# A change to a kernel

A Trainium2 kernel in raw Bass. Each change is traced through the code before it is run; then its result is given, and at the end why.

## The inputs

From the reference program:

~~~python
D_MODEL = 1024
BATCH = 1
SEQ = 1024
DEPTH = 1
HEAD_DIM = 64
Q_BLOCK = 128
NSA_HEADS = 8
NSA_KV = 1
NSA_GROUP = NSA_HEADS // NSA_KV
CMP_STRIDE = 16
CMP_LEN = 2 * CMP_STRIDE
CMP_HID = 256
SEL_BLOCK = 64
SEL_TOPK = 8
NSA_WINDOW = 512
SB_HEADS = 4
SWA_HEADS = 4
SWA_KV = 2
SWA_GROUP = SWA_HEADS // SWA_KV
SWA_WINDOW = 128
N_EXPERTS = 16
N_GROUPS = 4
EXPERTS_PER_GROUP = N_EXPERTS // N_GROUPS
TOP_K = 2
D_EXPERT = D_MODEL // 2
MOE_BLOCK = 512
N_BRANCH = 3
EPS = 1e-6
NEG = -1e30
BIG = 1e30
A_WIDTH = NSA_HEADS * HEAD_DIM
B_WIDTH = SB_HEADS * HEAD_DIM
C_WIDTH = SWA_HEADS * HEAD_DIM
IN_WIDTHS = (A_WIDTH, 6 * NSA_KV * HEAD_DIM, 3 * NSA_HEADS, 3 * B_WIDTH, C_WIDTH, 2 * SWA_KV * HEAD_DIM, N_BRANCH * D_MODEL)
N_IN = sum(IN_WIDTHS)
kernel_name = "hybrid_nsa_stickbreak_swa_moe"
f32 = jnp.float32
_drawn_inputs = setup_inputs
def setup_inputs(seed: int = 0) -> dict:
    key = jax.random.key(seed)
    ks = jax.random.split(key, 27)
    nrm = lambda k, shape, s: jax.random.normal(k, shape, f32) * s
    L, D, HD = DEPTH, D_MODEL, HEAD_DIM
    return {
        "x": nrm(ks[0], (BATCH, SEQ, D), 1.0),
        "c": nrm(ks[1], (BATCH, D), 1.0),
        "w_ada": nrm(ks[2], (L, D, 6 * D), 0.5 * D ** -0.5),
        "b_ada": nrm(ks[3], (L, 6 * D), 0.02),
        "g_norm_mix": 1.0 + nrm(ks[4], (L, D), 0.02),
        "g_norm_moe": 1.0 + nrm(ks[5], (L, D), 0.02),
        "w_in": nrm(ks[6], (L, D, N_IN), D ** -0.5),
        "cmp_pe_k": nrm(ks[7], (L, CMP_LEN, HD), 0.02),
        "cmp_w1_k": nrm(ks[8], (L, CMP_LEN * HD, CMP_HID), (CMP_LEN * HD) ** -0.5),
        "cmp_w2_k": nrm(ks[9], (L, CMP_HID, HD), CMP_HID ** -0.5),
        "cmp_pe_v": nrm(ks[10], (L, CMP_LEN, HD), 0.02),
        "cmp_w1_v": nrm(ks[11], (L, CMP_LEN * HD, CMP_HID), (CMP_LEN * HD) ** -0.5),
        "cmp_w2_v": nrm(ks[12], (L, CMP_HID, HD), CMP_HID ** -0.5),
        "nsa_q_gain": 1.0 + nrm(ks[13], (L, HD), 0.02),
        "nsa_k_gain": 1.0 + nrm(ks[14], (L, 3, HD), 0.02),
        "swa_q_gain": 1.0 + nrm(ks[15], (L, HD), 0.02),
        "swa_k_gain": 1.0 + nrm(ks[16], (L, HD), 0.02),
        "swa_sinks": nrm(ks[17], (L, SWA_HEADS), 1.0),
        "w_branch_a": nrm(ks[18], (L, A_WIDTH, D), A_WIDTH ** -0.5),
        "w_branch_b": nrm(ks[19], (L, B_WIDTH, D), B_WIDTH ** -0.5),
        "w_branch_c": nrm(ks[20], (L, C_WIDTH, D), C_WIDTH ** -0.5),
        "w_out": nrm(ks[21], (L, D, D), D ** -0.5),
        "w_router": nrm(ks[22], (D, N_EXPERTS), D ** -0.5),
        "router_bias": nrm(ks[23], (N_EXPERTS,), 0.01),
        "w_exp_gate": nrm(ks[24], (L, N_EXPERTS, D, D_EXPERT), D ** -0.5),
        "w_exp_up": nrm(ks[25], (L, N_EXPERTS, D, D_EXPERT), D ** -0.5),
        "w_exp_down": nrm(ks[26], (L, N_EXPERTS, D_EXPERT, D), D_EXPERT ** -0.5),
    }
def setup_inputs(seed=0):
    import zlib
    import numpy as np
    out = dict(_drawn_inputs(seed))
    spreads = {}
    factors = {'g_norm_mix': 6.001,
     'g_norm_moe': 2.734,
     'cmp_pe_k': 8.0,
     'cmp_w2_k': 2.855,
     'cmp_pe_v': 8.0,
     'nsa_q_gain': 8.0,
     'nsa_k_gain': 8.0,
     'swa_q_gain': 6.429,
     'swa_k_gain': 6.577,
     'swa_sinks': 187.451}
    for name, (base, spread) in spreads.items():
        noise = np.random.default_rng([zlib.crc32(name.encode()), seed]).standard_normal(out[name].shape)
        drawn = base * np.exp(spread * noise) if base else spread * noise
        out[name] = __import__('jax').numpy.asarray(drawn.astype(out[name].dtype))
    for name, factor in factors.items():
        out[name] = (out[name] * factor).astype(out[name].dtype)
    return out
~~~

## The kernel

This version passes the check below. Parts that the changes do not touch are left out, as marked.

~~~python
from contextlib import ExitStack
import numpy as np
import concourse.bass as bass
from concourse import mybir
ALU = mybir.AluOpType
ACT = mybir.ActivationFunctionType
AX = mybir.AxisListType
F32 = mybir.dt.float32
F32R = mybir.dt.float32r
BF16 = mybir.dt.bfloat16
I32 = mybir.dt.int32
U32 = mybir.dt.uint32
P = 128
BANK = 512
HD = 64
EPS = 1e-6
MASKED = -1e30
NSA_H, SB_H, SWA_H = 8, 4, 4
CMP_STRIDE, CMP_LEN, CMP_HID = 16, 32, 256
SEL_BLOCK, SEL_TOPK, NSA_WINDOW = 64, 8, 512
N_GROUPS = 4
ROW_POS, ROW_SEL, AUG = 64, 96, 112
GELU_C = 1.5957691216057308
FORCE, TAKEN, TAKEN_MIN = 1e30, 3e30, 2.5e30
SLOT = 4096
# ... lines 26 to 32 left out
        self.eng, self.sem, self.n = eng, sem, 0
# ... lines 34 to 38 left out
def hybrid_trunk(nc, x, c, w_ada, b_ada, g_norm_mix, g_norm_moe, w_in, cmp_pe_k, cmp_w1_k, cmp_w2_k, cmp_pe_v,
                 cmp_w1_v, cmp_w2_v, nsa_q_gain, nsa_k_gain, swa_q_gain, swa_k_gain, swa_sinks, w_branch_a,
                 w_branch_b, w_branch_c, w_out, w_router, router_bias, w_exp_gate, w_exp_up, w_exp_down, out):
    _, T, D = x.shape
    NT, NK = T // P, D // P
    NE, DE = w_exp_gate.shape[1], w_exp_gate.shape[3]
    A_W, B_W, C_W = NSA_H * HD, SB_H * HD, SWA_H * HD
    NC = T // CMP_STRIDE - 1
# ... lines 47 to 54 left out
    x2d = x.rearrange("b t d -> (b t) d")
    out2d = out.rearrange("b t d -> (b t) d")
# ... lines 57 to 59 left out
    with ctx:
        def sb(name, shape, dt=F32):
            return ctx.enter_context(nc.sbuf_tensor(name, shape, dt))
# ... lines 63 to 66 left out
        def sem(name):
            return ctx.enter_context(nc.semaphore(name))
        arena = [twice(f"arena{i}", [P, 2 * SLOT]) for i in range(3)]
        def part_of(i, a=0, b=SLOT, r=0):
            return arena[i // 2][r][:, i % 2 * SLOT + a:i % 2 * SLOT + b]
# ... lines 72 to 84 left out
        bc, bc_r = twice("bc", [P, 8 * T])
        qbT, kbT, qcT, kcT = (bc[:, 2 * T * i:2 * T * (i + 1)].rearrange("p (g t) -> p g t", g=2) for i in range(4))
        ga_bc, gm_bc = sb("ga_bc", [P, D]), sb("gm_bc", [P, D])
# ... lines 88 to 90 left out
        swa_bias = sb("swa_bias", [P, SWA_H, 2 * P])
# ... lines 92 to 104 left out
        psum = ctx.enter_context(nc.psum_tensor("psum", [P, 8, BANK], F32))
# ... lines 106 to 224 left out
        before = None
# ... lines 226 to 251 left out
                s["T"].append(slots[tile0]["cmp"])
# ... lines 253 to 331 left out
        GATE_BANK = psum[:, 3, :]
        gate_w = [part_of(0, i * NK * P, (i + 1) * NK * P).rearrange("p (k n) -> p k n", k=NK) for i in range(3)]
        z_stage = [part_of(0, 3 * NK * P + i * BANK, 3 * NK * P + (i + 1) * BANK) for i in range(2)]
        gate_in, branch_in = [sem(f"gate_in{i}") for i in range(3)], [sem(f"branch_in{i}") for i in range(2)]
        g_full, z_ok = sem("g_full"), sem("z_ok")
        z_out, z_in = [sem("z_out0"), sem("z_out1")], [sem("z_in0"), sem("z_in1")]
# ... lines 338 to 340 left out
        def branch_w(m):
            a = m % 4 * NK * P
            return part_of(4 + m // 4, a, a + NK * P).rearrange("p (k n) -> p k n", k=NK)
        def z_group(m):
            return part_of(2 + m % 2, 0, 6 * BANK)
        oT = heads[:, :].rearrange("p (n k t) -> p n k t", n=NT, k=NK)
        yT = bc[:, :].rearrange("p (k t) -> p k t", k=NK)
        x1 = heads[:, :].rearrange("p (n d) -> p n d", n=NT)
        gated = kv[:, 2 * BANK:3 * BANK]
        xr = [kv[:, (2 + i) * D:(3 + i) * D] for i in range(2)]
# ... lines 351 to 361 stand in the diff
            "out_full", "x1_ok", "x1_sq", "x1_rstd", "xn2_ok", "xn2_out", "xn2T_full", "h2T_act", "h2T_dve", "rt_full"))
        wr_in = sem("wr_in")
        mod_rows, mod_rows_act, x1_out = sem("mod_rows"), sem("mod_rows_act"), sem("x1_out")
        a2_bc, b2_bc = kv[:, 0:D], kv[:, D:2 * D]
        route = [kv[:, i * P:(i + 1) * P] for i in range(12)]
        r3 = [r.rearrange("p (n e) -> p n e", n=NT) for r in route]
        iota_e, iota_m = sb("iota_e", [P, NE]), sb("iota_m", [P, NT])
        chosen = sb("chosen", [P, P], BF16)
        ones_b, before_b = sb("ones_b", [P, P], BF16), sb("before_b", [P, P], BF16)
# ... lines 371 to 385 stand in the diff
        def w_raw(e, i):
            return part_of(3 * (e % 2) + i)
# ... lines 388 to 404 stand in the diff
        @block.sync
        def _(sp):
# ... lines 407 to 417 left out
            for n in range(2):
                sp.dma_start(xt[n], x2d[n * P:(n + 1) * P, :]).then_inc(x_in[n], 16)
            for i in ORDER[0:5]:
                load(i)
            for n in range(2, NT):
                sp.dma_start(xt[n], x2d[n * P:(n + 1) * P, :]).then_inc(x_in[n], 16)
# ... lines 424 to 436 left out
            for g in range(N_GATE):
                sp.wait_ge(z_ok, g + 1)
# ... lines 439 to 446 stand in the diff
                                 ).then_inc(branch_in[m // 4], 16)
            for i in range(2):
# ... lines 449 to 452 left out
            sp.wait_ge(t_full, n_g)
            sp.wait_ge(pv_done, n_v)
# ... lines 455 to 460 stand in the diff
            def load_expert(e, i):
                w = (wge, wue, wde)[i]
                sp.dma_start(as_k(w_raw(e, i), i), w[e]).then_inc(expert_w[3 * (e % 2) + i], 16)
            sp.wait_ge(mix_done, 3 * 2 * NK)
            for i in range(3):
                load_expert(1, i)
            load_expert(0, 2)
# ... lines 468 to 481 stand in the diff
            sp.wait_ge(dest_ok, 1)
            for e in range(2, NE):
                b_next = sp.value_load(plan_i[0:1, NE + e - 1:NE + e], min_val=1, max_val=N_BLK - 1)
                for i, read in enumerate((gate_full, up_full, y_full)):
# ... lines 486 to 500 stand in the diff
            one(pool.memset(ident[:, :], 0.0))
            one(pool.affine_select(out=ident[:, :], in_=ident[:, :], compare_op=ALU.not_equal, fill=1.0, base=0,
                                   pattern=[[-1, P]], channel_multiplier=1))
            one(pool.tensor_copy(identb[:, :], ident[:, :]))
            one(pool.memset(gain[ROW_POS:ROW_SEL, 0:1], 8.0))
            one(pool.memset(ones_f[:, :], 1.0))
# ... lines 507 to 513 left out
            pool.dma_start(ga_bc[:, :], b_ada[0, 2 * D:3 * D].partition_broadcast(P)).then_inc(gain_in, 16)
            pool.dma_start(gm_bias, b_ada[0, 5 * D:6 * D].partition_broadcast(P)).then_inc(gain_in, 16)
# ... lines 516 to 539 left out
            for t, base, step, mult in ((tri_causal, 0, -1, 1), (tri_low, -1, 1, -1), (tri_strict, -1, -1, 1)):
                one(pool.memset(t[:, :], 0.0))
                one(pool.affine_select(out=t[:, :], in_=t[:, :], compare_op=ALU.is_ge, fill=MASKED, base=base,
                                       pattern=[[step, P]], channel_multiplier=mult))
            one(pool.memset(stair[:, :], 0.0))
            one(pool.affine_select(out=stair[:, :], in_=stair[:, :], compare_op=ALU.is_ge, fill=MASKED,
                                   base=16 * 56 - (CMP_LEN - 1), pattern=[[-CMP_STRIDE, 120]], channel_multiplier=1))
            one(pool.iota(swa_bias[:, 0, :], pattern=[[-1, 2 * P]], base=P, channel_multiplier=1,
                          allow_small_or_imprecise_dtypes=True))
# ... lines 549 to 555 left out
            for k in (kwinT, kslcT):
                pos = k[ROW_POS:ROW_SEL, :]
                one(pool.iota(pos, pattern=[[1, T]], base=0, channel_multiplier=0, allow_small_or_imprecise_dtypes=True))
                one(pool.affine_select(out=pos, in_=pos, compare_op=ALU.is_equal, fill=0.0, base=0,
                                       pattern=[[0, T]], channel_multiplier=1))
            blocks = kslcT[ROW_SEL:AUG, :]
            one(pool.memset(blocks, 1.0))
            one(pool.affine_select(out=blocks, in_=blocks, compare_op=ALU.is_ge, fill=0.0, base=0,
                                   pattern=[[1, T]], channel_multiplier=-SEL_BLOCK))
            one(pool.affine_select(out=blocks, in_=blocks, compare_op=ALU.is_ge, fill=0.0, base=SEL_BLOCK - 1,
                                   pattern=[[-1, T]], channel_multiplier=SEL_BLOCK))
            cend = kcmpT[ROW_POS:ROW_SEL, :]
            one(pool.iota(cend, pattern=[[CMP_STRIDE, NC + 1]], base=CMP_LEN - 1, channel_multiplier=0,
                          allow_small_or_imprecise_dtypes=True))
            one(pool.affine_select(out=cend, in_=cend, compare_op=ALU.is_equal, fill=0.0, base=0,
                                   pattern=[[0, NC + 1]], channel_multiplier=1))
            one(pool.iota(force[:, :, :], pattern=[[-2, NT], [1, NSEL]], base=0, channel_multiplier=0,
                          allow_small_or_imprecise_dtypes=True))
            pool.iota(stp[:, 30:31], pattern=[[0, 1]], base=0, channel_multiplier=1,
                      allow_small_or_imprecise_dtypes=True).then_inc(tables, 1)
# ... lines 576 to 581 left out
            for m, r in enumerate(rides):
# ... lines 583 to 585 left out
                    pool.wait_ge(sb_arg, m)
                pool.tensor_scalar(zl[:, 0:w], zs[:, 0:w], 40.0, 0.0, ALU.subtract, ALU.max).then_inc(sb_sp, 1)
            one(pool.iota(iota_e[:, :], pattern=[[1, NE]], base=0, channel_multiplier=0,
# ... lines 589 to 632 stand in the diff
            act.wait_ge(rowsT, 1)
            act.wait_ge(cond_ok, 1)
            act.activation(cond[:, :], cols[:, 0:NK], ACT.Exp, scale=-1.0).then_inc(cond_e, 1)
# ... lines 636 to 709 left out
            for q, s in enumerate(slots):
                u = s["unit"]
                if u:
# ... lines 713 to 717 left out
                    col = {"win": 0, "slc": NSA_H, "swa": 2 * NSA_H}[k] + u["h"]
# ... lines 719 to 722 left out
                    act.activation(prob[q % 2][:, 0:w], src, ACT.Exp, bias=negm[:, q % 4:q % 4 + 1],
                                   accum_out=den[:, u["n"] % 2, col:col + 1]).then_inc(p_ok, 1)
# ... lines 725 to 741 left out
                if r:
# ... lines 743 to 745 left out
                    act.activation(zs[:, 0:w], score_buf(r)[:, 0:w], ACT.Copy).then_inc(sb_z, 1)
                g, ks = gate_steps(q)
                if NK - 1 in ks:
# ... lines 749 to 751 left out
                    act.activation(z_stage[g % 2], GATE_BANK, ACT.Copy).then_inc(z_ok, 1)
# ... lines 753 to 755 left out
            act.wait_ge(mix_done, 3 * 2 * NK)
            act.wait_ge(y_ok, 4 * NK)
            act.wait_ge(mod_rows, 1)
            act.activation(a2_bc.rearrange("p (a d) -> p a d", a=2), psum[:, 4:6, :], ACT.Copy).then_inc(mod_rows_act, 1)
            for n in range(NT + 1):
                if n < NT:
# ... lines 762 to 764 left out
                    act.activation(xr[n % 2], x1[:, n, :], ACT.Square, accum_out=st[:, SSX:SSX + 1]).then_inc(x1_sq, 1)
                if n:
                    act.wait_ge(xn2T_full, n)
                    act.activation(h2T[:, 4:8, :], psum[:, 5, :].rearrange("p (k t) -> p k t", k=4),
                                   ACT.Copy).then_inc(h2T_act, 1)
            act.wait_ge(rt_full, NT)
            act.activation(route[0], psum[:, 6, 0:P], ACT.Sigmoid).then_inc(score_ok, 1)
            def expert_weights_hi(e, b_e):
                for i, read in enumerate((gate_full, up_full, y_full)):
# ... lines 774 to 776 left out
                    for c in range(2):
                        cs = slice(c * SLOT // 2, (c + 1) * SLOT // 2)
                        act.activation(ew_hi[i][:, cs], w_raw(e, i)[:, cs], ACT.Copy).then_inc(w_hi_ok, 1)
            def expert_tokens_hi():
                for h in range(2):
# ... lines 782 to 801 stand in the diff
                if e:
                    expert_weights_hi(e, b_e)
                with act.Fori(b_e, b_next) as j:
                    expert_out_act(j)
                    act.wait_ge(gate_full, j + 2)
                    act.activation(silu_g, psum[:, 0, :], ACT.Silu).then_inc(silu_ok, 1)
                    act.wait_ge(aT_full, j * 2 + 1)
                    act.activation(aT_hi[:, 0:2, :], psum[:, 4, 0:2 * P].rearrange("p (k t) -> p k t", k=2),
                                   ACT.Copy).then_inc(aT_hi_ok, 1)
                    act.wait_ge(aT_full, j * 2 + 2)
                    act.activation(aT_hi[:, 2:4, :], psum[:, 7, 0:2 * P].rearrange("p (k t) -> p k t", k=2),
                                   ACT.Copy).then_inc(aT_hi_ok, 1)
# ... lines 814 to 822 stand in the diff
            dve.wait_ge(rowsT, 1)
            own(dve.tensor_copy(peT[:, :], psum[:, 7, P:P + CMP_LEN]))
            dve.tensor_copy(cols[:, :], psum[:, 7, 0:9 * NK]).then_inc(cond_ok, 1)
# ... lines 826 to 1115 left out
            for n in range(NT + 1):
                if n < NT:
                    dve.wait_ge(out_full, n + 1)
                    dve.wait_ge(xr_in[n % 2], 16 * (n // 2 + 1))
                    if n:
                        dve.wait_ge(xn2_ok, n)
# ... lines 1122 to 1124 left out
                    dve.tensor_tensor(x1[:, n, :], x1[:, n, :], xr[n % 2], ALU.add).then_inc(x1_ok, 1)
# ... lines 1126 to 1128 left out
                if n < NT:
# ... lines 1130 to 1135 left out
                    dve.tensor_tensor(xn2, xn2, b2_bc, ALU.add).then_inc(xn2_ok, 1)
            score, val, t_a, oh1, oh2, t_b = r3[0], r3[1], r3[2], r3[3], r3[4], r3[5]
            dve.wait_ge(routing_tables, 1)
            dve.wait_ge(wr_in, 32)
            dve.wait_ge(score_ok, 1)
# ... lines 1141 to 1155 left out
            def first_best(dst, src, tmp_, mx, w):
# ... lines 1157 to 1161 left out
                own(dve.tensor_tensor(dst, tmp_, b3(mx, w), ALU.is_equal))
            first_best(g3[4], g3[0], g3[1], red[0], N_GROUPS)
            own(dve.tensor_scalar(g_[4], g_[4], -MASKED, MASKED, ALU.mult, ALU.add))
            own(dve.tensor_tensor(v4, v4, g_[4].unsqueeze(2).to_broadcast([P, NG8, NE // N_GROUPS]), ALU.add))
            first_best(oh1, val, t_a, red[0], NE)
            own(dve.scalar_tensor_tensor(val, oh1, 2 * MASKED, val, ALU.mult, ALU.add))
            first_best(oh2, val, t_a, red[0], NE)
# ... lines 1169 to 1175 stand in the diff
            for n in range(1, NT):
                own(dve.tensor_tensor(run[:, n, :], run[:, n - 1, :], tot[:, n - 1, :], ALU.add))
            cnt = route[8][:, 64:64 + NE]
            own(dve.tensor_tensor(cnt, run[:, NT - 1, :], tot[:, NT - 1, :], ALU.add))
            t8 = route[2].rearrange("p (e m) -> p e m", e=NE)
            own(dve.tensor_tensor(t8, cnt.unsqueeze(2).to_broadcast([P, NE, NT]),
                                  iota_m[:, :].unsqueeze(1).to_broadcast([P, NE, NT]), ALU.is_gt))
            nb, base, last = plan_f[:, 0:NE], plan_f[:, NE:2 * NE], plan_f[:, 2 * NE:2 * NE + 1]
# ... lines 1184 to 1188 left out
            own(dve.tensor_tensor(base, ends, nb, ALU.subtract))
            own(dve.tensor_copy(last, ends[:, NE - 1:NE]))
            own(dve.tensor_scalar(plan_f[:, 2 * NE + 1:2 * NE + 2], last, -1.0, float(N_BLK), ALU.mult, ALU.add))
            own(dve.tensor_copy(plan_i[:, :], plan_f[:, :]))
            own(dve.tensor_tensor(pos, pos, run, ALU.add))
            own(dve.scalar_tensor_tensor(pos, base.unsqueeze(1).to_broadcast([P, NT, NE]), float(P), pos,
                                         ALU.mult, ALU.add))
            for j, oh in enumerate((oh1, oh2)):
# ... lines 1197 to 1202 stand in the diff
            own(dve.tensor_tensor(red[1], w12[:, 0, :], w12[:, 1, :], ALU.add))
# ... lines 1204 to 1209 stand in the diff
                    dve.wait_ge(w_hi_ok, 6 * e + c + 1)
                    dve.tensor_tensor(ew_lo(e, i)[:, cs], w_raw(e, i)[:, cs], ew_hi[i][:, cs].bitcast(F32),
                                      ALU.subtract).then_inc(w_lo_ok, 1)
            def expert_tokens_lo(j):
                for h in range(2):
                    dve.wait_ge(xs_hi_ok, j * 2 + h + 1)
# ... lines 1216 to 1229 stand in the diff
                b_e, b_next = b_next, dve.value_load(plan_i[0:1, NE + e + 1:NE + e + 2], min_val=1, max_val=N_BLK - 1)
# ... lines 1231 to 1237 stand in the diff
                        cs = slice(c * 2 * P, (c + 1) * 2 * P)
                        dve.tensor_tensor(act_a[:, cs], silu_g[:, cs], psum[:, 1, cs], ALU.mult).then_inc(a_ok, 1)
                    for c in range(2):
                        dve.wait_ge(aT_hi_ok, j * 2 + c + 1)
                        ins = dve.tensor_tensor(aT_lo[:, 2 * c:2 * c + 2, :],
                                                psum[:, (4, 7)[c], 0:2 * P].rearrange("p (k t) -> p k t", k=2),
# ... lines 1244 to 1258 stand in the diff
                c = r % 4 * 4
                pe.wait_ge(ada_ok, r + 1)
                for j in range(4):
# ... lines 1262 to 1308 left out
            for s in range(4 * NT + 1):
                ch, n = divmod(s, NT)
                if s < 4 * NT:
# ... lines 1312 to 1320 left out
                    for k in range(NK):
                        mm = pe.matmul(psum[:, 4 + s % 3, 0:w], hT[:, k, n * P:(n + 1) * P],
# ... lines 1323 to 1473 left out
            def gate_matmuls(q):
                g, ks = gate_steps(q)
                t, hf = divmod(g, 2)
                for k in ks:
# ... lines 1478 to 1482 left out
                    mm = pe.matmul(GATE_BANK, gate_w[t % 3][:, k, :], hT[:, k, hf * BANK:(hf + 1) * BANK],
                                   start=(k == 0), stop=(k == NK - 1))
                    if k == NK - 1:
                        mm.then_inc(g_full, 1)
# ... lines 1487 to 1508 left out
            for r in range(3 * 2 * NK):
# ... lines 1510 to 1512 left out
                if r >= 4:
                    pe.wait_ge(mix_done, r - 3)
                k0, k1 = ((0, 4), (4, 6), (6, 8))[b]
                for k in range(k0, k1):
                    mm = pe.matmul(psum[:, 2 * (r % 4) + 1, :], branch_w(m)[:, k, :],
                                   oT[:, hf * 4:(hf + 1) * 4, k, :], start=(k == k0), stop=(k == k1 - 1))
                mm.then_inc(mix_full, 1)
            def router(n):
                for k in range(NK):
                    mm = pe.matmul(psum[:, 6, n * NE:(n + 1) * NE], h2T[:, k, :], wr[:, k, :],
                                   start=(k == 0), stop=(k == NK - 1))
                mm.then_inc(rt_full, 1)
            pe.wait_ge(y_ok, 4 * NK)
            for i, m in enumerate((mod_a2, mod_b2)):
                for k in range(NK):
                    mm = pe.matmul(psum[:, 4 + 2 * i + k // 4, (k % 4) * P:(k % 4 + 1) * P], m[:, k:k + 1].to_broadcast([P, P]),
                                   ident[:, :], start=True, stop=True)
            mm.then_inc(mod_rows, 1)
# ... lines 1531 to 1533 left out
            for n in range(NT + 2):
                if n < NT:
                    if n >= 2:
                        pe.wait_ge(x1_ok, n - 1)
                    for h in range(2):
                        for k in range(NK):
                            mm = pe.matmul(psum[:, 2 * (n % 2) + h, :], yT[:, k, n * P:(n + 1) * P],
# ... lines 1541 to 1551 stand in the diff
                    ins.then_inc(xn2T_full, 1)
            pe.wait_ge(h2T_act, NT)
            pe.wait_ge(h2T_dve, NT)
            router(NT - 1)
            pe.wait_ge(routing_tables, 1)
# ... lines 1557 to 1562 stand in the diff
                                       ident[:, :])
                ins.then_inc(full, 1)
            def project_tokens(i, e, w_hi, w_lo, full):
# ... lines 1566 to 1571 left out
                for k in range(NK):
                    if k % 4 == 0:
                        pe.wait_ge(w_lo_ok, c0 + k // 4 + 1)
                    mm = pe.matmul(out, xs_hi[:, k, :], w_lo[:, k, :], start=False, stop=(k == NK - 1))
                mm.then_inc(full, 1)
            pe.nop().then_inc(xsT_full, 1)
            pe.nop().then_inc(gate_full, 1)
            pe.nop().then_inc(up_full, 1)
            pe.nop().then_inc(y_full, 1)
            pe.wait_ge(xs_in, 16)
# ... lines 1582 to 1584 left out
            for e in range(NE):
                b_e, b_next = b_next, pe.value_load(plan_i[0:1, NE + e + 1:NE + e + 2], min_val=1, max_val=N_BLK - 1)
                hi, lo = [as_k(ew_hi[i], i) for i in range(3)], [as_k(ew_lo(e, i), i) for i in range(3)]
                with pe.Fori(b_e, b_next) as j:
                    pe.wait_ge(xs_lo_ok, j + 1)
                    pe.wait_ge(a_ok, j * 2 + 1)
                    project_tokens(0, e, hi[0], lo[0], gate_full)
                    project_tokens(1, e, hi[1], lo[1], up_full)
                    pe.wait_ge(xs_in, j * 16 + 32)
                    expert_tokens(0, xsT_half)
                    for c in range(2):
                        pe.wait_ge(a_ok, j * 2 + 2 + c)
                        for k in range(2):
                            ins = pe.transpose(psum[:, (4, 7)[c], k * P:(k + 1) * P],
# ... lines 1599 to 1606 stand in the diff
                            pe.wait_ge(aT_hi_ok, j * 2 + k // 2 + 1)
                        for h in range(2):
                            hs = slice(h * BANK, (h + 1) * BANK)
                            pe.matmul(psum[:, 5 + h, :], aT_hi[:, k, :], lo[2][:, k, hs], start=(k == 0), stop=False)
                            pe.matmul(psum[:, 5 + h, :], aT_hi[:, k, :], hi[2][:, k, hs], start=False, stop=False)
                    pe.wait_ge(aT_lo_ok, j + 1)
                    for k in range(4):
                        for h in range(2):
                            mm = pe.matmul(psum[:, 5 + h, :], aT_lo[:, k, :], hi[2][:, k, h * BANK:(h + 1) * BANK],
                                           start=False, stop=(k == 3))
                    mm.then_inc(y_full, 1)
def kernel(**inputs):
    import concourse.bacc as bacc
    from concourse.bass_utils import run_bass_kernel_spmd
    nc = bacc.Bacc("TRN2", target_bir_lowering=False, num_devices=1)
    arrays, args = {}, []
    for name in NAMES:
# ... lines 1624 to 1629 stand in the diff
~~~

## The check

Each version is built for the chip and then run in the instruction-level simulator with its race detector on. The run must end, and the outputs must be finite and agree with the reference within bounds. A version can fail by a data race, a semaphore race, a deadlock, NaN or inf, wrong values, a read of memory that it has not written, or a refusal by the build. The simulator fills memory that was never written with NaN and refuses most reads of bytes that still belong to an earlier tile. The race detector takes semaphore waits and drains, with what follows from them, as order. Queue order serves between TensorE's matmuls and transposes, except in the row-tile case below; on another engine it does not order a compute instruction's write after an earlier compute instruction's read, whatever the distance. It also counts as data races, when nothing orders them, two engines on one PSUM bank and 32-partition quadrant, reads included; two matmuls from different row tiles of one tiling mode into one bank and quadrant; and two Pool instructions in which different Q7 cores both read or both write the same 16 partitions, the cores being counted from each operand's start partition. A wait on an engine's compute instruction covers its earlier compute instructions. Most reads of SBUF or PSUM bytes last written under another tensor's name are refused, padding included.

## Change 1, to the kernel above

~~~diff
--- before.py
+++ after.py
@@ -351,11 +351,8 @@
         xn2, h2T = kv[:, 4 * D:5 * D], kv[:, 5 * D:6 * D].rearrange("p (k t) -> p k t", k=NK)
         wr, rbias = sb("wr", [P, NK, NE]), sb("rbias", [P, NE])
         N_BLK = 2 * T // P + NE
-        xn_dram = nc.dram_tensor("xn_dram", [T, D], F32, kind="Internal").ap()
-        x1_dram = nc.dram_tensor("x1_dram", [T, D], F32, kind="Internal").ap()
+        xn_dram = nc.dram_tensor("xn_dram", [T + P, D], F32, kind="Internal").ap()
         z_dram = nc.dram_tensor("z_dram", [NK, P, 6 * BANK], F32, kind="Internal").ap()
-        y_dram = nc.dram_tensor("y_dram", [(N_BLK + 1) * P, D], F32, kind="Internal").ap()
-        slot_tok = nc.dram_tensor("slot_tok", [(N_BLK + 2) * P, 1], U32, kind="Internal").ap()
         mix_full, sig_ok, mix_done, y_ok = (sem(s) for s in ("mix_full", "sig_ok", "mix_done", "y_ok"))
         xr_in = [sem("xr_in0"), sem("xr_in1")]
         out_full, x1_ok, x1_sq, x1_rstd, xn2_ok, xn2_out, xn2T_full, h2T_act, h2T_dve, rt_full = (sem(s) for s in (
@@ -371,15 +368,22 @@
         w12, dest_f = sb("w12", [P, 2, NT]), sb("dest_f", [P, 2, NT])
         dest = sb("dest", [P, 2, NT], U32)
         plan_f, plan_i = sb("plan_f", [P, 2 * NE + 2]), sb("plan_i", [P, 2 * NE + 2], I32)
-        tok_id, zero_u = sb("tok_id", [P, NT], U32), sb("zero_u", [P, N_BLK + 2], U32)
-        score_ok, chosen_ok, rank_full, dest_ok, table_zero, table_ok, routing_tables = (sem(s) for s in (
-            "score_ok", "chosen_ok", "rank_full", "dest_ok", "table_zero", "table_ok", "routing_tables"))
+        slot_idx, slot_w = sb("slot_idx", [P, N_BLK + 2], U32), sb("slot_w", [P, N_BLK + 2])
+        in_idx, out_idx, w_cur = sb("in_idx", [P, 1], U32), sb("out_idx", [P, 1], U32), sb("w_cur", [P, 1])
+        pb_u, pb_f = sb("pb_u", [P, 2, 2 * NT], U32), sb("pb_f", [P, 2, 2 * NT])
+        tok_less, spare_row = sb("tok_less", [P, 2 * NT]), sb("spare_row", [P, 1])
+        iota_p, iota_b = swa_bias[:, 0, 0:P], swa_bias[:, 1, 0:N_BLK]
+        hot_p = bc[:, 6 * D:8 * D].rearrange("p (a s) -> p a s", a=2 * NT)
+        hot_b, hot_t = (bc[:, 4 * D + i * BANK:4 * D + (i + 1) * BANK].rearrange("p (a b) -> p a b", a=2 * NT) for i in range(2))
+        score_ok, chosen_ok, rank_full, dest_ok, routing_tables = (sem(s) for s in (
+            "score_ok", "chosen_ok", "rank_full", "dest_ok", "routing_tables"))
+        hot_ok, hot_w_ok, slot_full, slot_w_full, slot_ok, slot_w_ok = (sem(s) for s in (
+            "hot_ok", "hot_w_ok", "slot_full", "slot_w_full", "slot_ok", "slot_w_ok"))
         xs = kv[:, 2 * D:3 * D]
         xs_hi, xs_lo = (kv_r[:, i * D:(i + 1) * D].rearrange("p (k t) -> p k t", k=NK) for i in (3, 4))
         aT_hi, aT_lo = (kv_r[:, 5 * D + i * BANK:5 * D + (i + 1) * BANK].rearrange("p (k t) -> p k t", k=4) for i in range(2))
         silu_g, act_a = bc[:, 4 * D:4 * D + BANK], bc[:, 4 * D + BANK:5 * D]
         y_sb = bc[:, 5 * D:6 * D]
-        idx = sb("idx", [P, 1], U32)
         ew_hi = [heads_r[:, 0:SLOT], heads_r[:, SLOT:2 * SLOT], bc_r[:, 0:SLOT]]
         def ew_lo(e, i):
             return part_of(3 * (e % 2) + i, r=1)
@@ -388,17 +392,14 @@
         def as_k(w, i):
             return w.rearrange("p (k n) -> p k n", k=(NK, NK, 4)[i])
         expert_w = [sem(f"expert_w{i}") for i in range(6)]
-        idx_in, xs_in, xsT_half, xsT_full, xs_hi_ok, xs_lo_ok = (sem(s) for s in (
-            "idx_in", "xs_in", "xsT_half", "xsT_full", "xs_hi_ok", "xs_lo_ok"))
+        xs_in, xsT_half, xsT_full, xs_hi_ok, xs_lo_ok = (sem(s) for s in (
+            "xs_in", "xsT_half", "xsT_full", "xs_hi_ok", "xs_lo_ok"))
         w_hi_ok, w_lo_ok = sem("w_hi_ok"), sem("w_lo_ok")
-        gate_full, up_full, silu_ok, a_ok, aT_full, aT_hi_ok, aT_lo_ok, y_full, y_act, y_dve, y_out = (
-            sem(s) for s in ("gate_full", "up_full", "silu_ok", "a_ok", "aT_full", "aT_hi_ok", "aT_lo_ok", "y_full", "y_act",
-                             "y_dve", "y_out"))
+        gate_full, up_full, silu_ok, a_ok, aT_full, aT_hi_ok, aT_lo_ok, y_full, y_scaled, y_gated, y_out = (
+            sem(s) for s in ("gate_full", "up_full", "silu_ok", "a_ok", "aT_full", "aT_hi_ok", "aT_lo_ok", "y_full", "y_scaled",
+                             "y_gated", "y_out"))
+        in_idx_ok, w_cur_ok, y_zero = sem("in_idx_ok"), sem("w_cur_ok"), sem("y_zero")
         wge, wue, wde = (w.rearrange("l e (k p) n -> (l e) p k n", p=P) for w in (w_exp_gate, w_exp_up, w_exp_down))
-        pair = [[part_of((2 * n + j) // 4, (2 * n + j) % 4 * D, ((2 * n + j) % 4 + 1) * D) for j in range(2)] for n in range(NT)]
-        res = [part_of(4 + n // 4, n % 4 * D, (n % 4 + 1) * D) for n in range(NT)]
-        pair_in, res_in = [sem(f"pair_in{n}") for n in range(NT)], [sem(f"res_in{i}") for i in range(4)]
-        scaled, comb_ok, out_st = sem("scaled"), sem("comb_ok"), sem("out_st")
         spare_out = sem("spare_out")
         pool_go, sp_go = sem("pool_go"), sem("sp_go")
         block = ctx.enter_context(nc.Block())
@@ -439,8 +440,9 @@
                 sp.dma_start(z_dram[g // 6, :, g % 6 * BANK:(g % 6 + 1) * BANK], z_stage[g % 2]).then_inc(z_out[g % 2], 16)
                 if g % 2 and g // 2 + 3 < N_GATE // 2:
                     load_gate(g // 2 + 3)
-                if g <= N_BLK:
-                    sp.dma_start(y_dram[g * P:(g + 1) * P, :], x2d[0:P, :]).then_inc(spare_out, 16)
+                if g == 0:
+                    sp.dma_start(xn_dram[T:T + P, :], x2d[0:P, :]).then_inc(spare_out, 16)
+                    sp.dma_start(out2d[T:T + P, :], x2d[0:P, :]).then_inc(spare_out, 16)
             for m in range(NK):
                 for w, k0, k1 in ((w_branch_a, 0, 4), (w_branch_b, 4, 6), (w_branch_c, 6, 8)):
                     sp.dma_start(branch_w(m)[:, k0:k1, :], w.rearrange("l (k p) n -> p (l k) n", p=P)[:, :, m * P:(m + 1) * P]
@@ -455,6 +457,8 @@
             load_z(0)
             load_z(1)
             load(L_OUT + 1)
+            for n in range(2):
+                sp.dma_start(xr[n], x2d[n * P:(n + 1) * P, :]).then_inc(xr_in[n], 16)
             for m in range(2, NK):
                 sp.wait_ge(mix_done, 6 * (m - 1))
                 load_z(m)
@@ -468,14 +472,14 @@
             for n in range(NT):
                 if n >= 2:
                     sp.wait_ge(xn2_ok, n - 1)
-                sp.dma_start(xr[n % 2], x2d[n * P:(n + 1) * P, :]).then_inc(xr_in[n % 2], 16)
+                    sp.dma_start(xr[n % 2], x2d[n * P:(n + 1) * P, :]).then_inc(xr_in[n % 2], 16)
                 if n:
                     sp.wait_ge(xn2_ok, n)
                     sp.dma_start(xn_dram[(n - 1) * P:n * P, :], xn2).then_inc(xn2_out, 16)
-                    sp.dma_start(x1_dram[(n - 1) * P:n * P, :], x1[:, n - 1, :]).then_inc(x1_out, 16)
+                    sp.dma_start(out2d[(n - 1) * P:n * P, :], x1[:, n - 1, :]).then_inc(x1_out, 16)
             sp.wait_ge(xn2_ok, NT)
             sp.dma_start(xn_dram[(NT - 1) * P:NT * P, :], xn2).then_inc(xn2_out, 16)
-            sp.dma_start(x1_dram[(NT - 1) * P:NT * P, :], x1[:, NT - 1, :]).then_inc(x1_out, 16)
+            sp.dma_start(out2d[(NT - 1) * P:NT * P, :], x1[:, NT - 1, :]).then_inc(x1_out, 16)
             wait_used(sp, L_OUT + 1)
             load_expert(0, 0)
             load_expert(0, 1)
@@ -486,15 +490,6 @@
                     sp.wait_ge(read, b_next + 1)
                     sp.nop().then_inc(sp_go, 1)
                     load_expert(e, i)
-            n_blk = sp.value_load(plan_i[0:1, 2 * NE:2 * NE + 1], min_val=NE, max_val=N_BLK - 1)
-            sp.wait_ge(y_full, n_blk + 1)
-            sp.nop().then_inc(sp_go, 1)
-            for n in range(NT):
-                sp.dma_start(res[n], x1_dram[n * P:(n + 1) * P, :]).then_inc(res_in[n // 2], 16)
-            for n in range(NT):
-                sp.wait_ge(comb_ok, n + 1)
-                sp.dma_start(out2d[n * P:(n + 1) * P, :], res[n]).then_inc(out_st, 16)
-            sp.wait_ge(out_st, 16 * NT)
         @block.gpsimd
         def _(pool):
             one = Chain(pool, pool_own)
@@ -589,44 +584,57 @@
                           allow_small_or_imprecise_dtypes=True))
             one(pool.iota(iota_m[:, :], pattern=[[P, NT]], base=0, channel_multiplier=0,
                           allow_small_or_imprecise_dtypes=True))
-            one(pool.iota(tok_id[:, :], pattern=[[P, NT]], base=0, channel_multiplier=1))
-            one(pool.memset(zero_u[:, :], 0))
+            one(pool.iota(slot_idx[:, :], pattern=[[0, N_BLK + 2]], base=T, channel_multiplier=1))
+            one(pool.memset(slot_w[:, :], 0.0))
+            one(pool.iota(tok_less[:, :].rearrange("p (j n) -> p j n", j=2), pattern=[[0, 2], [P, NT]], base=-T,
+                          channel_multiplier=1, allow_small_or_imprecise_dtypes=True))
+            one(pool.iota(spare_row[:, :], pattern=[[0, 1]], base=T, channel_multiplier=1,
+                          allow_small_or_imprecise_dtypes=True))
+            pool.wait_ge(mix_done, 1)
+            one(pool.iota(iota_p, pattern=[[1, P]], base=0, channel_multiplier=0, allow_small_or_imprecise_dtypes=True))
+            one(pool.iota(iota_b, pattern=[[1, N_BLK]], base=0, channel_multiplier=0, allow_small_or_imprecise_dtypes=True))
             one(pool.memset(ones_b[:, :], 1.0))
             one(pool.memset(before_b[:, :], 1.0))
             pool.affine_select(out=before_b[:, :], in_=before_b[:, :], compare_op=ALU.is_gt, fill=0.0, base=0,
                                pattern=[[1, P]], channel_multiplier=-1).then_inc(routing_tables, 1)
-            pool.dma_start(slot_tok.rearrange("(p j) o -> p (j o)", p=P), zero_u[:, :]).then_inc(table_zero, 16)
             for n in range(NT):
                 pool.wait_ge(x1_sq, n + 1)
                 one(pool.tensor_scalar(stp[:, 0:1], st[:, SSX:SSX + 1], 1.0 / D, EPS, ALU.mult, ALU.add))
                 pool.tensor_tensor(stp[:, 1:2], stp[:, 0:1], half[:, 0:1], ALU.pow).then_inc(x1_rstd, 1)
-            pool.wait_ge(table_zero, 16)
-            pool.wait_ge(dest_ok, 1)
-            for n in range(NT):
-                for j in range(2):
-                    pool.indirect_dma_start(slot_tok, bass.IndirectOffsetOnAxis(ap=dest[:, j, n:n + 1], axis=0),
-                                            tok_id[:, n:n + 1], None).then_inc(table_ok, 16)
-            pool.wait_ge(table_ok, 16 * 2 * NT)
+            pool.wait_ge(out_full, NT)
+            pool.memset(y_sb, 0.0).then_inc(y_zero, 1)
+            pool.wait_ge(y_zero, 1)
             pool.wait_ge(xn2_out, 16 * NT)
+            pool.wait_ge(x1_out, 16 * NT)
+            pool.wait_ge(spare_out, 32)
+            def gather(col):
+                pool.tensor_copy(in_idx[:, :], slot_idx[:, col]).then_inc(in_idx_ok, 1)
+            pool.wait_ge(slot_ok, 1)
+            gather(slice(2, 3))
+            pool.wait_ge(in_idx_ok, 1)
+            pool.indirect_dma_start(xs, None, xn_dram, bass.IndirectOffsetOnAxis(ap=in_idx[:, 0:1], axis=0)).then_inc(xs_in, 16)
             n_blk = pool.value_load(plan_i[0:1, 2 * NE:2 * NE + 1], min_val=NE, max_val=N_BLK - 1)
-            def load_list(j):
-                pool.dma_start(idx[:, :], slot_tok[bass.ds(j * P + P, P), :] if not isinstance(j, int) else slot_tok[P:2 * P, :]).then_inc(idx_in, 16)
-            load_list(0)
-            with pool.Fori(0, n_blk + 1) as j:
-                pool.wait_ge(idx_in, j * 16 + 16)
-                pool.wait_ge(xsT_full, j + 1)
-                pool.nop().then_inc(pool_go, 1)
-                pool.indirect_dma_start(xs, None, xn_dram, bass.IndirectOffsetOnAxis(ap=idx[:, 0:1], axis=0)
+            def add_rows(j):
+                pool.wait_ge(y_scaled, j + 1)
+                pool.tensor_tensor(y_sb, y_sb, gm_bc[:, :], ALU.mult).then_inc(y_gated, 1)
+                pool.tensor_copy(out_idx[:, :], slot_idx[:, bass.ds(j, 1)]).then_inc(y_gated, 1)
+                pool.wait_ge(y_gated, j * 2 + 2)
+                pool.indirect_dma_start(out2d, bass.IndirectOffsetOnAxis(ap=out_idx[:, 0:1], axis=0), y_sb, None,
+                                        compute_op=ALU.add).then_inc(y_out, 16)
+            with pool.Fori(0, n_blk) as j:
+                add_rows(j)
+                pool.wait_ge(xs_in, j * 16 + 16)
+                pool.wait_ge(xsT_full, j + 2)
+                gather(bass.ds(j + 3, 1))
+                pool.wait_ge(in_idx_ok, j + 2)
+                pool.indirect_dma_start(xs, None, xn_dram, bass.IndirectOffsetOnAxis(ap=in_idx[:, 0:1], axis=0)
                                         ).then_inc(xs_in, 16)
-                pool.wait_ge(xs_in, j * 16 + 16)
-                load_list(j + 1)
+                pool.wait_ge(y_out, j * 16 + 16)
+            add_rows(n_blk)
+            pool.wait_ge(y_out, n_blk * 16 + 16)
+            add_rows(n_blk + 1)
             pool.wait_ge(y_out, n_blk * 16 + 32)
             pool.nop().then_inc(pool_go, 1)
-            for n in range(NT):
-                for j in range(2):
-                    pool.indirect_dma_start(pair[n][j], None, y_dram,
-                                            bass.IndirectOffsetOnAxis(ap=dest[:, j, n:n + 1], axis=0)
-                                            ).then_inc(pair_in[n], 16)
         @block.scalar
         def _(act):
             own = Chain(act, act_own)
@@ -782,20 +790,20 @@
                     act.activation(xs_hi[:, 4 * h:4 * h + 4, :], psum[:, 2 + h, :].rearrange("p (k t) -> p k t", k=4),
                                    ACT.Copy).then_inc(xs_hi_ok, 1)
             def expert_out_act(j):
+                act.activation(w_cur[:, :], slot_w[:, bass.ds(j + 1, 1)], ACT.Copy).then_inc(w_cur_ok, 1)
+                act.wait_ge(w_cur_ok, j + 1)
                 act.wait_ge(y_full, j + 1)
                 act.wait_ge(y_out, j * 16 + 16)
-                act.activation(y_sb[:, BANK:D], psum[:, 6, :], ACT.Copy).then_inc(y_act, 1)
-                act.wait_ge(y_act, j + 1)
-                act.wait_ge(y_dve, j + 1)
-                act.dma_start(y_dram[bass.ds(j * P, P), :], y_sb).then_inc(y_out, 16)
+                act.activation(y_sb.rearrange("p (a d) -> p a d", a=2), psum[:, 5:7, :], ACT.Copy, scale=w_cur[:, 0:1]
+                               ).then_inc(y_scaled, 1)
             act.wait_ge(x1_out, 16 * NT)
             expert_weights_hi(0, None)
             act.wait_ge(xsT_full, 2)
             expert_tokens_hi()
             act.wait_ge(dest_ok, 1)
             n_blk = act.value_load(plan_i[0:1, 2 * NE:2 * NE + 1], min_val=NE, max_val=N_BLK - 1)
-            act.wait_ge(spare_out, 16 * (N_BLK + 1))
-            act.nop().then_inc(y_out, 16)
+            act.wait_ge(slot_w_ok, 1)
+            act.nop().then_inc(y_scaled, 1)
             b_next = 0
             for e in range(NE):
                 b_e, b_next = b_next, act.value_load(plan_i[0:1, NE + e + 1:NE + e + 2], min_val=1, max_val=N_BLK - 1)
@@ -814,9 +822,6 @@
                     act.wait_ge(xsT_full, j + 3)
                     expert_tokens_hi()
             expert_out_act(n_blk)
-            for n in range(NT):
-                act.wait_ge(pair_in[n], 32)
-                act.activation(pair[n][0], pair[n][0], ACT.Copy, scale=w12[:, 0, n:n + 1]).then_inc(scaled, 1)
         @block.vector
         def _(dve):
             own = Chain(dve, dve_own)
@@ -1169,7 +1174,7 @@
             dve.tensor_tensor(chosen[:, :].rearrange("p (n e) -> p n e", n=NT), oh1, oh2, ALU.add).then_inc(chosen_ok, 1)
             dve.wait_ge(rank_full, 1)
             pos, tot = r3[9], r3[10]
-            own(dve.tensor_scalar(route[9], psum[:, 7, 0:P], float(P), None, ALU.add))
+            own(dve.tensor_copy(route[9], psum[:, 7, 0:P]))
             own(dve.tensor_copy(route[10], psum[:, 7, P:2 * P]))
             run = r3[11]
             own(dve.memset(run[:, 0, :], 0.0))
@@ -1197,6 +1202,19 @@
                 own(dve.tensor_tensor(t_a, pos, oh, ALU.mult))
                 own(dve.tensor_reduce(dest_f[:, j, :], t_a, AX.X, ALU.add))
             dve.tensor_copy(dest[:, :, :], dest_f[:, :, :]).then_inc(dest_ok, 1)
+            dve.wait_ge(dest_ok, 1)
+            dest16 = dest[:, :, :].rearrange("p j n -> p (j n)")
+            own(dve.tensor_scalar(pb_u[:, 0, :], dest16, P - 1, None, ALU.bitwise_and))
+            own(dve.tensor_scalar(pb_u[:, 1, :], dest16, 7, None, ALU.logical_shift_right))
+            own(dve.tensor_copy(pb_f[:, :, :], pb_u[:, :, :]))
+            own(dve.tensor_tensor(hot_b, iota_b.unsqueeze(1).to_broadcast([P, 2 * NT, N_BLK]),
+                                  pb_f[:, 1, :].unsqueeze(2).to_broadcast([P, 2 * NT, N_BLK]), ALU.is_equal))
+            own(dve.tensor_tensor(tok_less[:, :], tok_less[:, :], pb_f[:, 0, :], ALU.subtract))
+            own(dve.tensor_tensor(hot_t, hot_b, tok_less[:, :].unsqueeze(2).to_broadcast([P, 2 * NT, N_BLK]), ALU.mult))
+            for i in range(2):
+                js = slice(i * NT, (i + 1) * NT)
+                dve.tensor_tensor(hot_p[:, js, :], iota_p.unsqueeze(1).to_broadcast([P, NT, P]),
+                                  pb_f[:, 0, js].unsqueeze(2).to_broadcast([P, NT, P]), ALU.is_equal).then_inc(hot_ok, 1)
             for j, oh in enumerate((oh1, oh2)):
                 own(dve.tensor_tensor(t_a, score, oh, ALU.mult))
                 own(dve.tensor_reduce(w12[:, j, :], t_a, AX.X, ALU.add))
@@ -1204,6 +1222,12 @@
             own(dve.reciprocal(red[1], red[1]))
             for j in range(2):
                 own(dve.tensor_tensor(w12[:, j, :], w12[:, j, :], red[1], ALU.mult))
+            dve.tensor_tensor(hot_b, hot_b, w12[:, :, :].rearrange("p j n -> p (j n)").unsqueeze(2).to_broadcast([P, 2 * NT, N_BLK]),
+                              ALU.mult).then_inc(hot_w_ok, 1)
+            dve.wait_ge(slot_full, 1)
+            dve.tensor_scalar(slot_idx[:, 2:N_BLK + 2], psum[:, 6, 0:N_BLK], spare_row[:, 0:1], None, ALU.add).then_inc(slot_ok, 1)
+            dve.wait_ge(slot_w_full, 1)
+            dve.tensor_copy(slot_w[:, 2:N_BLK + 2], psum[:, 6, N_BLK:2 * N_BLK]).then_inc(slot_w_ok, 1)
             def expert_weights_lo(e):
                 for c in range(6):
                     i, cs = c // 2, slice(c % 2 * SLOT // 2, (c % 2 + 1) * SLOT // 2)
@@ -1216,14 +1240,9 @@
                     ins = dve.tensor_tensor(xs_lo[:, 4 * h:4 * h + 4, :], psum[:, 2 + h, :].rearrange("p (k t) -> p k t", k=4),
                                             xs_hi[:, 4 * h:4 * h + 4, :].bitcast(F32), ALU.subtract)
                 ins.then_inc(xs_lo_ok, 1)
-            def expert_out_dve(j):
-                dve.wait_ge(y_full, j + 1)
-                dve.wait_ge(y_out, j * 16 + 16)
-                dve.tensor_copy(y_sb[:, 0:BANK], psum[:, 5, :]).then_inc(y_dve, 1)
             expert_weights_lo(0)
             expert_tokens_lo(0)
             dve.wait_ge(dest_ok, 1)
-            n_blk = dve.value_load(plan_i[0:1, 2 * NE:2 * NE + 1], min_val=NE, max_val=N_BLK - 1)
             dve.nop().then_inc(a_ok, 1)
             b_next = 0
             for e in range(NE):
@@ -1231,7 +1250,6 @@
                 if e:
                     expert_weights_lo(e)
                 with dve.Fori(b_e, b_next) as j:
-                    expert_out_dve(j)
                     dve.wait_ge(silu_ok, j + 1)
                     dve.wait_ge(up_full, j + 2)
                     for c in range(2):
@@ -1244,15 +1262,6 @@
                                                 aT_hi[:, 2 * c:2 * c + 2, :].bitcast(F32), ALU.subtract)
                     ins.then_inc(aT_lo_ok, 1)
                     expert_tokens_lo(j + 1)
-            expert_out_dve(n_blk)
-            for n in range(NT):
-                dve.wait_ge(pair_in[n], 32)
-                dve.wait_ge(scaled, n + 1)
-                dve.wait_ge(res_in[n // 2], 32)
-                y1, y2 = pair[n]
-                own(dve.scalar_tensor_tensor(y1, y2, w12[:, 1, n:n + 1], y1, ALU.mult, ALU.add))
-                own(dve.tensor_tensor(y1, y1, gm_bc[:, :], ALU.mult))
-                dve.tensor_tensor(res[n], res[n], y1, ALU.add).then_inc(comb_ok, 1)
         @block.tensor
         def _(pe):
             def ada_columns(r):
@@ -1541,11 +1550,11 @@
                                            slot(slot_of(L_OUT + h))[:, k, :], start=(k == 0), stop=(k == NK - 1))
                     mm.then_inc(out_full, 1)
                 if 1 <= n <= NT:
-                    pe.wait_ge(xn2_ok, n)
                     if n >= 2:
                         pe.wait_ge(h2T_act, n - 1)
                         pe.wait_ge(h2T_dve, n - 1)
                         router(n - 2)
+                    pe.wait_ge(xn2_ok, n)
                     for k in range(NK):
                         ins = pe.transpose(psum[:, 4 + k // 4, (k % 4) * P:(k % 4 + 1) * P], xn2[:, k * P:(k + 1) * P],
                                            ident[:, :])
@@ -1557,6 +1566,15 @@
             pe.wait_ge(chosen_ok, 1)
             pe.matmul(psum[:, 7, 0:P], before_b[:, :], chosen[:, :], start=True, stop=True)
             pe.matmul(psum[:, 7, P:2 * P], ones_b[:, :], chosen[:, :], start=True, stop=True).then_inc(rank_full, 1)
+            for a in range(2 * NT):
+                if a % NT == 0:
+                    pe.wait_ge(hot_ok, a // NT + 1)
+                mm = pe.matmul(psum[:, 6, 0:N_BLK], hot_p[:, a, :], hot_t[:, a, :], start=(a == 0), stop=(a == 2 * NT - 1))
+            mm.then_inc(slot_full, 1)
+            pe.wait_ge(hot_w_ok, 1)
+            for a in range(2 * NT):
+                mm = pe.matmul(psum[:, 6, N_BLK:2 * N_BLK], hot_p[:, a, :], hot_b[:, a, :], start=(a == 0), stop=(a == 2 * NT - 1))
+            mm.then_inc(slot_w_full, 1)
             def expert_tokens(half, full):
                 for k in range(4 * half, 4 * half + 4):
                     ins = pe.transpose(psum[:, 2 + half, (k % 4) * P:(k % 4 + 1) * P], xs[:, k * P:(k + 1) * P],
@@ -1599,8 +1617,7 @@
                                                act_a[:, (2 * c + k) * P:(2 * c + k + 1) * P], ident[:, :])
                         ins.then_inc(aT_full, 1)
                     expert_tokens(1, xsT_full)
-                    pe.wait_ge(y_act, j + 1)
-                    pe.wait_ge(y_dve, j + 1)
+                    pe.wait_ge(y_scaled, j + 2)
                     for k in range(4):
                         if k % 2 == 0:
                             pe.wait_ge(w_lo_ok, 6 * e + 5 + k // 2)
@@ -1624,6 +1641,7 @@
         a = np.ascontiguousarray(inputs[name])
         arrays[f"in_{name}_dram"] = a
         args.append(nc.dram_tensor(f"in_{name}_dram", a.shape, mybir.dt.from_np(a.dtype), kind="ExternalInput").ap())
-    args.append(nc.dram_tensor("out_0_dram", inputs["x"].shape, F32, kind="ExternalOutput").ap())
+    b, t, d = inputs["x"].shape
+    args.append(nc.dram_tensor("out_0_dram", (b, t + P, d), F32, kind="ExternalOutput").ap())
     hybrid_trunk(nc, *args)
-    return run_bass_kernel_spmd(nc, [arrays], core_ids=[0]).results[0]["out_0_dram"]
+    return np.ascontiguousarray(run_bass_kernel_spmd(nc, [arrays], core_ids=[0]).results[0]["out_0_dram"][:, :t])
~~~

### Trace

1. The diff in order.
 - DRAM: `xn_dram` grows to T+P = 1152 rows; `x1_dram`, `y_dram` and `slot_tok` go.
 - New SBUF: `slot_idx`/`slot_w` [P,34], the index and weight columns, `pb_u`, `pb_f`, `tok_less`, `spare_row`. `iota_p`/`iota_b` alias `swa_bias`; `hot_p`, `hot_b`, `hot_t` alias `bc`.
 - Semaphores: `hot_ok`, `hot_w_ok`, `slot_full`, `slot_w_full`, `slot_ok`, `slot_w_ok`, `in_idx_ok`, `w_cur_ok`, `y_zero`, `y_scaled`, `y_gated`; the pair/res/combine set goes.
 - SP: spare rows go to `xn_dram` and `out2d`; `xr` 0 and 1 load earlier; x1 goes to `out2d`; the tail goes.
 - Pool: new tables, gathers by `slot_idx`, scaling by `gm_bc`, accumulating scatter into `out2d`.
 - ACT: one scaled copy of banks 5 and 6 into `y_sb`.
 - DVE: `dest` loses its +P; one-hots are built; slot results are read from bank 6.
 - PE: a wait moves past `router(n - 2)`; two 16-matmul groups go into bank 6; `y_scaled` replaces `y_act`/`y_dve`.
 - Host: the output has T+P rows and is sliced.

2. Shapes. N_BLK = 2048/128+16 = 32. `hot_p` is 16·128 = 2048 words, `bc` 6D to 8D. `hot_b` and `hot_t` are 16·32 = 512 words each, 4D to 5D. `ew_hi[2]` covers 0 to 4D and `y_sb` 5D to 6D, so these do not overlap. `yT` covers all of `bc`, but DVE builds the one-hots after `rank_full`, which PE raises after its out-projection matmuls. Closed.

3. Does the table arithmetic give the token? For token t at slot partition p, `tok_less` becomes t − 1024 − p. The one-hot sum holds that at (p, block); adding `spare_row` = 1024+p gives t. An empty slot gives 1024+p, a spare row. These magnitudes are exact in fp32. Block b sits in column b+2, and columns 0 and 1 keep 1024+p from Pool's iota. Rows within one scatter are distinct, as the Trainium skill's DMA page requires for accumulating scatters.

4. Pool/ACT counts. At j=0 `add_rows(0)` waits `y_scaled` ≥ 1, from ACT's nop; `y_sb` is zero from the memset; column 0 aims at spare rows; `y_out` reaches 16. ACT j=0 reads `slot_w` column 1 = 0, waits `y_full` ≥ 1 and `y_out` ≥ 16, and makes `y_scaled` 2. PE's down projection waits `y_scaled` ≥ j+2 = 2. At j=5 Pool scatters column 5 (block 3), ACT scales block 4 with column 6 after `y_out` ≥ 96, and PE waits for `y_scaled` ≥ 7. At the end ACT raises it to n_blk+2, which `add_rows(n_blk + 1)` awaits; `y_out` ends at 16·(n_blk+2). No cycle appears.

5. Gathers. The first uses column 2 and takes `xs_in` to 16. Iteration j waits `xsT_full` ≥ j+2, so block j has been transposed, then fetches column j+3. At j = n_blk−1 ≤ 30 that is column 33 at most, inside 34. `in_idx` is rewritten only after `xs_in` ≥ 16j+16, and `out_idx` only after the previous `y_out`. Pool touches no PSUM here. Closed.

6. DRAM order. Are the x1 rows and spare rows down before the first accumulate? Pool waits `x1_out` ≥ 128, `xn2_out` ≥ 128 and `spare_out` ≥ 32, matching 8, 8 and 2 DMAs. Each scatter waits for the previous one's full count. Closed by those waits.

7. Table inputs. `slot_idx`, `slot_w`, `tok_less`, `spare_row` and the iotas are written before Pool's `routing_tables` increment, which DVE awaits. `swa_bias` is reused after `mix_done` ≥ 1; its last reader is in left-out lines, as are the earlier users of `kv` that matter for the early `xr` loads. No verdict rests there.

8. Bank 6 on entry. Router results occupy columns 0 to 127, and ACT's Sigmoid reads them. PE's first slot matmul follows `chosen_ok`, which DVE raises after `score_ok`. So ACT's read is over before `psum[:, 6, 0:N_BLK]` is written. Closed.

9. Bank 6 between the two groups. PE ends group one with `mm.then_inc(slot_full, 1)`, then `pe.wait_ge(hot_w_ok, 1)`, then 16 matmuls into `psum[:, 6, N_BLK:2 * N_BLK]`. DVE runs `...then_inc(hot_w_ok, 1)`, then `dve.wait_ge(slot_full, 1)`, then `dve.tensor_scalar(slot_idx[:, 2:N_BLK + 2], psum[:, 6, 0:N_BLK], ...)`. Is PE's second group held until that read is done?

10. Following the edges: `hot_w_ok` comes from the DVE instruction before the read, so PE's wait covers nothing later. Once `slot_full` and `hot_w_ok` are both 1, DVE may read columns 0 to 31 while PE writes columns 32 to 63. `slot_ok`, raised by the read, is awaited only by Pool. `slot_w_full` holds DVE only for its second read. No path leads from the first read to PE's second group, or from that group's end to the first read.

11. Do disjoint columns save it? Both groups are 64 words of the same 2 KiB bank, and both instructions cover all four quadrants. The Trainium skill's PSUM page says a TensorE write and a VectorE read in one bank and quadrant collide even at different columns, and that guarding must be by bank and quadrant. The check counts the pair as a data race. The second group's `start` clears only written bits, so group one's data survives; the finding is the collision itself.

12. The second read, into `slot_w`, follows `slot_w_full`, and ACT touches bank 6 only after `slot_w_ok`; both are ordered. The moved `xn2_ok` wait still precedes the transposes into banks 4 and 5, and the `h2T` waits precede `router(n - 2)`.

13. Weighing: addressing, counts and DRAM order close on the printed lines. The unordered pair on bank 6 lies on a path run once in every execution, and no wait separates it on any schedule. The forecast is a data race, a PSUM bank conflict between DVE's `slot_idx` read and PE's `slot_w` matmuls.

Verdict before the run: it fails with a data race (chance of passing: 4 in 100).

### Result

The version failed with a data race.

~~~text
PsumBankConflict: PSUM bank conflict (core 0): DVE READ(psum) and the earlier PE WRITE(psum) both use PSUM bank 6, partitions 0-31, and nothing orders them: the earlier instruction is PE instruction #3562 and engine DVE is only synchronized with PE instructions through #3553.
Prior Instruction I-12847 :  PE Matmult out=[dt.float32@psum_set+3104:[[4096, 128], [1, 32]]] in=[dt.float32@bc_set+4352:[[8192, 128], [1, 32]], dt.float32@bc_set+7168:[[8192, 128], [1, 128]]] start_tensor_calc=False stop_tensor_calc=False tile_size=(128, 128) tile_position=(0, 0) 
Current Instruction I-6883 : DVE TensorScalarPtr wait:S[slot_full]>=1 out=[dt.uint32@slot_idx_set+2:[[34, 128], [1, 32]]] in=[dt.float32@psum_set+3072:[[4096, 128], [1, 32]], dt.float32@spare_row_set:[[1, 128], [1, 1]]] op0=AluOpType.add reverse0=False op1=AluOpType.bypass reverse1=False apply_transpose=False is_tensor_scalar_addr=False is_scalar_tensor_tensor=False is_tensor_tensor_scan=False negate_second_output=False  update:S[slot_ok]++1
~~~

## Trying a fix

Step 10 found this: PE #3562, a `start=False` matmul into `slot_w`'s bank 6 columns, is unordered with DVE's `slot_idx` read of that bank; DVE knows PE only through #3553. PE must await `slot_ok`, which that read raises, before the second group's first matmul.

~~~diff
--- before.py
+++ after.py
@@ -1573,4 +1573,5 @@
             mm.then_inc(slot_full, 1)
             pe.wait_ge(hot_w_ok, 1)
+            pe.wait_ge(slot_ok, 1)
             for a in range(2 * NT):
                 mm = pe.matmul(psum[:, 6, N_BLK:2 * N_BLK], hot_p[:, a, :], hot_b[:, a, :], start=(a == 0), stop=(a == 2 * NT - 1))
~~~

`slot_ok` rises when the first read completes, so all 16 matmuls of the second group follow it, and `slot_w_full` still orders the second read. No cycle arises: `slot_full` and `hot_w_ok` both rise before PE's new wait. The first use of `w_cur`, `y_sb` and the accumulating scatters is still untried; their printed waits close, including the reuse of `w_cur` through `silu_ok` and `aT_full`, so the remaining risk is a hidden second fault. Chance of passing: 87 in 100.

The patched version passed the check.

The run confirms that awaiting `slot_ok` removes the bank 6 conflict and that no second fault stood behind it in the simulator; the patched version was not run on a chip. It cures the fault and keeps the whole change, but gives up the overlap of the index read with the second group's matmuls. Putting that group in another bank would keep the overlap; bank 4 is likely free then.

## Why change 1 failed

The deciding rule, from the Trainium skill's PSUM page, is that two engines must be ordered by bank and quadrant, whatever the columns. Before the change no DVE read of bank 6 is printed, and after the router PE next wrote it in the down projection, behind `y_act` and `y_dve`.

A chip would be exposed too: the page reports `PSUM_COLLISION` and wrong read data when the accesses overlap, here possible damage to `slot_idx`. Not run on a chip.

The trace in hindsight. The forecast was right. Steps 9 to 11 decided it: they followed `hot_w_ok` back to an instruction before the read and refused disjoint columns as a defence. Step 7 left the last readers of `swa_bias` and `kv` to omitted lines; the patched version keeps those accesses and passed, so the check raised no objection there. The counts in steps 4 and 5 hold when recounted: `y_scaled` ends at n_blk+2, and the last gathered column is at most 30+3 = 33 of 34 columns, numbered from 0.

To carry over. When a change puts two matmul groups into one PSUM bank and another engine reads the first, check that either the second group waits for that read itself or the read waits for the second group's end, wherever the two touch a common quadrant. Disjoint columns of one bank and quadrant do not separate two engines.
